# A change to a kernel

A Trainium2 kernel in Tile. Each change is traced through the code before it is run; then its result is given, and at the end why.

## The inputs

From the reference program:

~~~python
D_MODEL = 1024
BATCH = 1
SEQ = 256
DEPTH = 2
GRID_W = 64
CTX_LEN = 256
MIX_WIDTH = D_MODEL
F_WIDTH = D_MODEL // 4
F_GROUPS = 4
F_GROUP_DIM = F_WIDTH // F_GROUPS
ATT_WIDTH = D_MODEL // 2
ATT_HEADS = 4
V_DIM = ATT_WIDTH // ATT_HEADS
QK_DIM = V_DIM // 2
ATT_SCALE = QK_DIM ** -0.5
Q_BLOCK = 128
ROPE_HALF = QK_DIM // 2
ROPE_FREQS = ROPE_HALF // 2
ROPE_BASE = 10000.0
LRU_WIDTH = D_MODEL // 4
LRU_BLOCKS = 4
LRU_BLOCK_DIM = LRU_WIDTH // LRU_BLOCKS
LRU_C = 8.0
CONV_W = 4
CONV_LEFT = (CONV_W - 1) // 2
Q_OFF = F_WIDTH
K_OFF = Q_OFF + ATT_HEADS * 2 * QK_DIM
V_OFF = K_OFF + ATT_HEADS * 2 * QK_DIM
Y_OFF = V_OFF + ATT_WIDTH
R_OFF = Y_OFF + LRU_WIDTH
IN_WIDTH = R_OFF + LRU_WIDTH
N_GROUPS = 4
EXPERTS_PER_GROUP = 8
N_EXPERTS = N_GROUPS * EXPERTS_PER_GROUP
TOP_K = 2
D_EXPERT = D_MODEL // 2
MOE_BLOCK = 256
N_MOD = 6
EPS = 1e-6
kernel_name = 'hybrid_fourier_diffattn_rglru_hmoe_dit'
~~~

The reference program's inputs, by name, type and shape:

~~~text
x: float32 [1, 256, 1024]
c: float32 [1, 1024]
ctx: float32 [1, 256, 1024]
c_ctx: float32 [1024]
w_mod: float32 [2, 1024, 6144]
b_mod: float32 [2, 6144]
norm1_g: float32 [2, 1024]
norm2_g: float32 [2, 1024]
w_in: float32 [2, 1024, 2304]
q_norm_g: float32 [2, 64]
k_norm_g: float32 [2, 64]
lambda_q1: float32 [2, 64]
lambda_k1: float32 [2, 64]
lambda_q2: float32 [2, 64]
lambda_k2: float32 [2, 64]
subln_g: float32 [2, 128]
conv_w: float32 [2, 4, 256]
conv_b: float32 [2, 256]
gate_a_w: float32 [2, 2, 4, 64, 64]
gate_a_b: float32 [2, 2, 256]
gate_x_w: float32 [2, 2, 4, 64, 64]
gate_x_b: float32 [2, 2, 256]
lru_lambda: float32 [2, 2, 256]
w_out: float32 [2, 1024, 1024]
w_group: float32 [2, 1024, 4]
b_group: float32 [2, 4]
w_router: float32 [2, 1024, 32]
b_router: float32 [2, 32]
w1: float32 [2, 32, 1024, 512]
w3: float32 [2, 32, 1024, 512]
w2: float32 [2, 32, 512, 1024]
~~~

## The kernel

This version passes the check below. Parts that the changes do not touch are left out, as marked.

~~~python
# ... lines 1 to 5 stand in the diff
from concourse._compat import with_exitstack
FT = mybir.dt.float32
FR = mybir.dt.float32r
BF = mybir.dt.bfloat16
I32 = mybir.dt.int32
AF = mybir.ActivationFunctionType
OP = mybir.AluOpType
AX = mybir.AxisListType
ET = mybir.EngineType
D = 1024
LAYERS = 2
NE = 32
EPS = 1e-6
CAP = 64
N_S = 18
N_W = 12
IDENT, SELCOL, UTRI, ONES, IOTA, T32, T4, THR, NEGH, ENDA = (
    0, 128, 224, 352, 480, 544, 576, 580, 587, 619)
DFTD, CT, ST, COS, SIN, ENDB = 0, 256, 768, 1280, 1408, 1536
CV_C, CV_N1, CV_CW, CV_CB, CV_GA, CV_GX, CV_LAM, CV_SUB, CV_BM, CV_END = 0, 16, 32, 48, 52, 60, 68, 76, 78, 110
@with_exitstack
def tile_backbone(
    ctx: ExitStack,
    tc: tile.TileContext,
    x: bass.AP,
    xc: bass.AP,
    w_mod: bass.AP,
    b_rows: bass.AP,
    norm2_g: bass.AP,
    w_in: bass.AP,
    qk_g: bass.AP,
    lamv: bass.AP,
    gates: bass.AP,
    w_out: bass.AP,
# ... lines 40 to 44 left out
    chan: bass.AP,
    const_a: bass.AP,
    const_b: bass.AP,
    out: bass.AP,
# ... lines 49 to 51 left out
):
    nc = tc.nc
    dbg = dbg or {}
    V, A, G, PE, SP = nc.vector, nc.scalar, nc.gpsimd, nc.tensor, nc.sync
    pp = ctx.enter_context(tc.tile_pool(name="persist", bufs=1))
    sp = ctx.enter_context(tc.tile_pool(name="slots", bufs=N_S))
# ... lines 58 to 64 stand in the diff
        return wp.tile([128, 512], dt, name="w", tag="w")
    def PS():
        return qp.tile([128, 512], FT, name="ps", tag="ps")
    def tiny(shape, tag, bufs=2, dt=FT):
        return tp.tile(shape, dt, name=tag, tag=tag, bufs=bufs)
    def f(ap):
        return ap.bitcast(FT)
    def v3(ap, b):
        return ap.rearrange("p (a b) -> p a b", b=b)
    def mm(o, l, r, start, stop):
        PE.matmul(o, l, r, start=start, stop=stop)
# ... lines 76 to 79 left out
    ca = pp.tile([128, ENDA], FT, name="ca")
# ... lines 81 to 91 left out
    def rpow(o, a, n):
        G.tensor_tensor(out=o, in0=a, in1=negh[:, 0:n], op=OP.pow)
# ... lines 94 to 96 left out
    def issue(n):
        while state["issued"] < min(n, len(stream)):
            key, src, kk = stream[state["issued"]]
            t = S()
            dst = t[:, 0:2048].rearrange("p (k f) -> p k f", k=kk)
# ... lines 102 to 106 left out
        while key not in loaded:
# ... lines 108 to 111 left out
    def ahead(n):
        issue(min(state["used"] + n, state["lim"]))
    def kp(ap):
        return ap.rearrange("(k p) f -> p k f", p=128)
    def s_mod(l, n):
        for h in range(2):
            stream.append((("mod", l, n, h), kp(w_mod[l, h * 512:(h + 1) * 512, n * 512:(n + 1) * 512]), 4))
    def s_in(l, a, n, name, hs=(0, 1)):
        if n == 512:
            for h in hs:
                stream.append((("in", l, name, h), kp(w_in[l, h * 512:(h + 1) * 512, a:a + 512]), 4))
        else:
            stream.append((("in", l, name, 0), kp(w_in[l, :, a:a + n]), 8))
    def s_out(l):
        for c in range(2):
            cs = slice(c * 512, (c + 1) * 512)
            stream.append((("out", l, c, 0), [kp(w_out[l, 0:256, cs]), kp(w_out[l, 768:1024, cs])], 4))
            stream.append((("out", l, c, 1), kp(w_out[l, 256:768, cs]), 4))
    def s_exp(l, e):
        for h in range(2):
            stream.append((("w1", l, e, h), kp(w1[l, e, h * 512:(h + 1) * 512, :]), 4))
# ... lines 133 to 141 stand in the diff
    s_in(0, 0, 256, "f")
    s_mod(0, 3)
    s_mod(0, 1)
# ... lines 145 to 153 stand in the diff
        s_exp(0, e)
    first_1 = len(stream)
    s_in(1, 1792, 512, "ry")
# ... lines 157 to 162 stand in the diff
    ahead(9)
    lv = W()
    A.dma_start(lv[:, 0:512].rearrange("p (l v d) -> p l v d", l=2, v=4),
                lamv[None].to_broadcast([128, 2, 4, 64]))
    bm = pp.tile([128, 512], FT, name="bm")
    A.dma_start(bm, b_rows)
    ps = PS()
    PE.transpose(ps[:, 0:CV_END], ch[0:CV_END, :], ident[0:CV_END, 0:CV_END])
    V.tensor_copy(cv, ps[:, 0:CV_END])
    utri = pp.tile([128, 128], BF, name="utri")
    ones = pp.tile([128, 128], BF, name="ones")
    V.tensor_copy(utri, ca[:, UTRI:UTRI + 128])
    V.tensor_copy(ones, ca[:, ONES:ONES + 128])
# ... lines 176 to 178 left out
    cond = pp.tile([128, 8, 32], FT, name="cond")
# ... lines 180 to 185 left out
    def small_terms():
        V.tensor_scalar(hb, cvs(CV_GA, 16), 0.5, None, op0=OP.mult)
        la = tiny([128, 8], "la", 1)
        lb = tiny([128, 8], "lb", 1)
        lc = tiny([128, 8], "lc", 1)
        lam8 = cvs(CV_LAM, 8)
        V.tensor_scalar(la, lam8, -1.0, None, op0=OP.mult)
        V.tensor_tensor(out=lb, in0=la, in1=lam8, op=OP.min)
        A.activation(lb, lb, AF.Exp)
        V.tensor_scalar(lc, lb, 2.0, None, op0=OP.add)
        V.reciprocal(lc, lc)
        V.tensor_mul(lb, lb, lc)
        V.tensor_mul(lc, lb, lb)
        pol = tiny([128, 8], "pol", 1)
        V.tensor_scalar(pol, lc, 1.0 / 17, 1.0 / 15, op0=OP.mult, op1=OP.add)
        for m in (13, 11, 9, 7, 5, 3, 1):
            V.tensor_mul(pol, pol, lc)
            V.tensor_scalar(pol, pol, 1.0 / m, None, op0=OP.add)
        V.tensor_mul(pol, pol, lb)
        V.tensor_scalar(la, la, 0.0, 4.0, op0=OP.max, op1=OP.mult)
        V.scalar_tensor_tensor(sp4, pol, 8.0, la, op0=OP.mult, op1=OP.add)
        lvv = lv.rearrange("p (l m t d) -> p (l m) t d", l=2, m=2, t=2)
        lpr = W()
        lprv = lpr[:, 0:256].rearrange("p (a d) -> p a d", d=64)
        V.tensor_mul(lprv, lvv[:, :, 0, :], lvv[:, :, 1, :])
        ls = tiny([128, 4], "ls", 1)
        V.reduce_sum(ls, lprv, axis=AX.X)
        A.activation(ls, ls, AF.Exp)
        lam_init = [0.8 - 0.6 * math.exp(-0.3 * l) for l in range(LAYERS)]
        for l in range(LAYERS):
            V.tensor_sub(lam[:, l:l + 1], ls[:, 2 * l:2 * l + 1], ls[:, 2 * l + 1:2 * l + 2])
            V.tensor_scalar(lam[:, l:l + 1], lam[:, l:l + 1], lam_init[l], -1.0, op0=OP.add, op1=OP.mult)
            V.tensor_scalar(subg[:, l:l + 1], cvs(CV_SUB + l, 1), 1.0 - lam_init[l], None, op0=OP.mult)
# ... lines 219 to 225 stand in the diff
            mm(pb, self[:, col:col + 1].to_broadcast([128, 128]), e, j == 0, j == 1)
    def run(g, n=99):
        for _ in range(n):
            if next(g, run) is run:
# ... lines 230 to 242 stand in the diff
            e = W()
            A.copy(e, ps)
        else:
            e = W(FR), W(FR)
# ... lines 247 to 266 stand in the diff
        V.tensor_sub(e[1], acc, f(e[0]))
        yield
# ... lines 269 to 281 stand in the diff
                mm(pc[:, 2 * j:2 * j + 96], e[:, j * 128:(j + 1) * 128], ca[:, SELCOL:SELCOL + 96], True, True)
            yield
            which, h = n // 2, n % 2
            dst = ab1[l][:, which, h * 4:(h + 1) * 4, :]
            b = cvs(CV_BM + 16 * l + 8 * which + 4 * h, 4)
            V.tensor_tensor(out=dst, in0=pc[:, 0:8].rearrange("p (a c) -> p a c", c=2),
                            in1=b[:, :, None].to_broadcast([128, 4, 2]), op=OP.add)
            if which == 1:
                g1 = cvs(CV_N1 + 8 * l + 4 * h, 4)
# ... lines 291 to 344 stand in the diff
        return ss, rs
    def stats(tt, junk, ss, rs):
        A.activation(junk, xres[:, tt], AF.Square, accum_out=ss[:, tt:tt + 1])
        G.tensor_scalar(ss[:, tt:tt + 1], ss[:, tt:tt + 1], 1.0 / D, EPS, op0=OP.mult, op1=OP.add)
        rpow(rs[:, tt:tt + 1], ss[:, tt:tt + 1], 1)
    def norm1(l):
        xn = [S(), S()]
        ss, rs = rstd_of(4, "n1")
        for tt in range(4):
            o = xn[tt // 2][:, (tt % 2) * D:(tt % 2 + 1) * D]
            stats(tt, o, ss, rs)
            V.tensor_scalar(o, xres[:, tt], rs[:, tt:tt + 1], None, op0=OP.mult)
        return xn
    def xpose(xn, d):
        ps = PS()
        for tt in range(4):
            a = (tt % 2) * D + d * 128
            PE.transpose(ps[:, tt * 128:(tt + 1) * 128], xn[tt // 2][:, a:a + 128], ident)
        return ps
    def hmake(l, src, d, hh, hl):
        t = W()
        for c in range(2):
            cs = slice((1 - c) * 256, (2 - c) * 256)
            A.activation(t[:, cs], src[:, cs], AF.Identity, bias=ab1[l][:, 0, d, c:c + 1], scale=ab1[l][:, 1, d, c:c + 1])
        o = slice((d % 4) * 512, (d % 4 + 1) * 512)
        V.tensor_copy(hh[d // 4][:, o], t)
        V.tensor_sub(hl[d // 4][:, o], t, f(hh[d // 4][:, o]))
    def split(src, n=512):
# ... lines 373 to 376 left out
    def win(l, name, n, hh, hl, outs):
        per = 4 if n == 512 else 8
        t, ws = [None], {}
        def prep(k):
            if k in ws or k > 7:
                return
            if k % per == 0:
                t[0] = take(("in", l, name, k // per))
                ahead(LOOK_MIX)
            src = t[0][:, (k % per) * n:(k % per + 1) * n]
            if n == 512:
                ws[k] = split(src)
            else:
                w = W(FR)
                ws[k] = w[:, 0:n], w[:, n:2 * n]
                A.copy(ws[k][0], src)
                G.tensor_sub(ws[k][1], src, f(ws[k][0]))
        def step(k, part=None):
            prep(k)
            wh, wl = ws[k]
            a = hh[k // 4][:, (k % 4) * 512:(k % 4 + 1) * 512]
            b = hl[k // 4][:, (k % 4) * 512:(k % 4 + 1) * 512]
            for o, first, i, ts in outs[slice(*part) if part else slice(0, 4)]:
                cs = slice(i * 128, (i + 1) * 128)
                if first:
                    mm(o, wh[:, cs], a[:, ts], k == 0, False)
                    mm(o, wh[:, cs], b[:, ts], False, False)
                    mm(o, wl[:, cs], a[:, ts], False, k == 7)
                else:
                    mm(o, a[:, cs], wh[:, 0:n], k == 0, False)
                    mm(o, b[:, cs], wh[:, 0:n], False, False)
                    mm(o, a[:, cs], wl[:, 0:n], False, k == 7)
        step.prep = prep
        return step
    def mixer(l):
        last = l == LAYERS - 1
# ... lines 413 to 418 stand in the diff
        sg = cb[:, ENDB + 256:ENDB + 512].rearrange("p (i j d) -> p i j d", i=2, j=2)
        def rope_tables(i):
            for j in range(2):
                V.tensor_mul(cg[:, i, j], cb[:, COS + j * 64:COS + (j + 1) * 64], qkg[:, i])
                gsw = qkg[:, i].rearrange("p (h s e) -> p h s e", h=2, s=2)
                sn = cb[:, SIN + j * 64:SIN + (j + 1) * 64].rearrange("p (h s e) -> p h s e", h=2, s=2)
# ... lines 425 to 479 stand in the diff
            u = pr[h].rearrange("p (s t) -> p s t", s=2)
            o = xr[:, h * 512:(h + 1) * 512].rearrange("p (s t) -> p s t", s=2)
            cw = CV_CW + 8 * l + h
            V.tensor_scalar(o, u, cvs(cw + 2, 1), cvs(CV_CB + 2 * l + h, 1), op0=OP.mult, op1=OP.add)
# ... lines 484 to 498 stand in the diff
        def lru_load(h):
            gw = W()
            A.dma_start(gw.rearrange("p (g d o) -> p g d o", g=2, d=2), gates[l, h])
            lru[h] = S(), S(), gw
        def lru_gates(h, d):
            s1, s2, gw = lru[h]
# ... lines 505 to 507 left out
            pa, pi = PS(), PS()
            mm(pa, gw[:, d * 128:(d + 1) * 128], xh, True, True)
            mm(pi, gw[:, 256 + d * 128:256 + (d + 1) * 128], xh, True, True)
# ... lines 511 to 523 left out
        def lru_rest(h):
            s1, s2, _ = lru.pop(h)
# ... lines 526 to 528 left out
            yield
            fwd, bwd = s2[:, 0:512], s2[:, 512:1024]
            V.tensor_tensor_scan(fwd, s1[:, 0:512], s1[:, 1024:1536], 0.0, op0=OP.mult, op1=OP.add)
            for c0, first in ((512, 0.0), (768, bwd[:, 0:1])):
                c = slice(c0, c0 + 256)
                V.tensor_tensor_scan(s2[:, c][:, ::-1], s1[:, c][:, ::-1], s1[:, 1024 + c0:1280 + c0][:, ::-1], first,
                                     op0=OP.mult, op1=OP.add)
            yield
            t = s2[:, 1024:1536]
            V.tensor_add(t[:, tok], fwd[:, tok], bwd[:, tok])
            V.scalar_tensor_tensor(t[:, tok], yg[:, h * 512:(h + 1) * 512][:, tok], 0.5, t[:, tok], op0=OP.mult, op1=OP.mult)
            tap(f"rec{l}{h}", t)
# ... lines 541 to 573 stand in the diff
                PE.transpose(pt[:, h * 128:(h + 1) * 128], o[:, h * 128:(h + 1) * 128], ident)
            if i == 1:
                A.copy(v3(kt, 512)[:, :, tt * 128:(tt + 1) * 128], v3(pt, 128))
# ... lines 577 to 642 stand in the diff
            po = fb[j]
            o = po[:, s * 256:(s + 1) * 256]
# ... lines 645 to 651 stand in the diff
                yield
                t = W()
                V.tensor_copy(t[:, tok], po[:, tok])
                tap(f"four{l}{j}", t)
                yield
                yield from parts_of(j, t)
        class Step:
            def __init__(self, qt, h):
# ... lines 660 to 666 stand in the diff
                    ps = PS()
                    mm(ps[:, 0:nk], qz[m][:, q], kt[:, h * 512:h * 512 + nk], True, True)
                    self.ps.append(ps)
                    V.reduce_max(self.mx[:, m:m + 1], ps[:, 0:nk], axis=AX.X)
                V.tensor_scalar(self.mx, self.mx, -0.125, None, op0=OP.mult)
            def exps(self):
                self.p = [W(), W()]
                self.rr = tiny([128, 2], "rr", 4)
                for m in range(2):
                    A.activation(self.p[m][:, 0:self.nk], self.ps[m][:, 0:self.nk], AF.Exp, bias=self.mx[:, m:m + 1],
                                 scale=0.125, accum_out=self.rr[:, m:m + 1])
            def mix(self):
# ... lines 679 to 686 left out
            def turn(self):
                nk, p = self.nk, self.p
                pt = PS()
# ... lines 690 to 699 left out
        def att_rms(qt):
# ... lines 701 to 703 left out
            ss = tiny([128, 4], "as", 2)
            V.reduce_sum(ss, v3(sq, 128), axis=AX.X)
            V.tensor_mul(ss, ss, i)
            V.tensor_mul(ss, ss, i)
            V.tensor_scalar(ss, ss, 1.0 / 128, EPS, op0=OP.mult, op1=OP.add)
            fs = tiny([128, 4], "af", 2)
            rpow(fs, ss, 4)
            return sq, fs
        def att_norm(qt, sq, fs):
            V.tensor_mul(fs, fs, ir[qt])
            V.tensor_tensor(out=v3(sq, 128), in0=v3(po[qt], 128), in1=fs[:, :, None].to_broadcast([128, 4, 128]), op=OP.mult)
        def att_out(qt, sq):
            pt = PS()
            for h in range(4):
                PE.transpose(pt[:, h * 128:(h + 1) * 128], sq[:, h * 128:(h + 1) * 128], ident)
# ... lines 719 to 726 stand in the diff
        n = len(seq)
# ... lines 728 to 745 stand in the diff
        for h in range(2):
            for d in range(2):
                at((h if last else 1 + 4 * h + d), lru_gates, h, d)
            at((3 + h) if last else 5 + 4 * h, lru_rest, h)
        lru_load(0)
        if last:
# ... lines 752 to 762 stand in the diff
            if j:
                steps[j - 1].turn()
            if j < n:
                steps[j].exps()
            active += [fn() for fn in todo[j]]
            advance()
            if norms:
                att_norm(*norms[0])
                outs.append(norms.pop(0)[0:2])
            elif outs:
                att_out(*outs.pop(0))
            if j < n:
                steps[j].mix()
            if j:
                steps[j - 1].av()
                if j % 4 == 0:
                    norms.append((seq[j - 1][0],) + att_rms(seq[j - 1][0]))
            if j == 4 and not last:
                lru_load(1)
            advance()
        while active:
# ... lines 784 to 794 stand in the diff
        nt = len(tts)
        r = {"tts": tts, "nt": nt}
        wg = W()
        G.memset(wg[:, 288:352], 0.0)
        A.dma_start(wg[:, 0:288].rearrange("p (k f) -> p k f", f=36), kp(w_gr[l]))
        bg = tiny([128, 36], "bg", 1)
        A.dma_start(bg, b_gr[l:l + 1].to_broadcast([128, 36]))
        s1h, s1l = [S(FR), S(FR)], [S(FR), S(FR)]
        ss = tiny([128, 4, 2], "n2s", 2)
        rs = tiny([128, 4], "n2r", 2)
        def square(i, c):
            j = W()
            A.activation(j, xres[:, tts[i], c * 512:(c + 1) * 512], AF.Square, accum_out=ss[:, i, c:c + 1])
        def gsl(i, c):
# ... lines 809 to 815 stand in the diff
            mm(p, mixh[b][:, a], wl, False, kk == 7)
        def src(c, kk):
            return raw[c][kk // 4][:, kk % 4 * 512:(kk % 4 + 1) * 512]
        ws = dict(enumerate(pre))
        pw = [PS() for _ in range(nt)]
        for kk in range(8):
            if kk == 1:
                last_out()
            for j in range(2, min(kk + 3, 8)):
                if j >= kk and j not in ws:
                    ws[j] = split(src(0, j))
            o = slice(kk % 4 * 512, (kk % 4 + 1) * 512)
# ... lines 828 to 832 left out
        for i, tt in enumerate(tts):
# ... lines 834 to 837 left out
        hh = [S(FR) for _ in range(nt // 2)]
        hl = [S(FR) for _ in range(nt // 2)]
# ... lines 840 to 860 left out
        def stage_c(i):
# ... lines 862 to 864 left out
            for b in range(2):
                pt = PS()
# ... lines 867 to 905 left out
        V.tensor_tensor(out=lg, in0=pl[:, 0:nt * 96].rearrange("p (t f) -> p t f", f=96)[:, :, 0:36],
                        in1=bg[:, None, :].to_broadcast([128, nt, 36]), op=OP.add)
        gl = lg[:, :, 0:4]
        c1 = [scratch(nt) for i in range(8)]
# ... lines 910 to 915 left out
        V.reduce_max(c1[0], gl, axis=AX.X)
        V.tensor_tensor(out=g4, in0=gl, in1=b3(c1[0], 4), op=OP.is_equal)
        V.tensor_tensor(out=g4, in0=g4, in1=t4, op=OP.mult)
        V.reduce_max(c1[1], g4, axis=AX.X)
        V.tensor_tensor(out=g4, in0=g4, in1=b3(c1[1], 4), op=OP.is_equal)
        V.tensor_scalar(g4, g4, 1e30, -1e30, op0=OP.mult, op1=OP.add)
        em = scratch(nt, 32)
        V.tensor_tensor(out=em.rearrange("p t (g e) -> p t g e", g=4), in0=lg[:, :, 4:36].rearrange("p t (g e) -> p t g e", g=4),
                        in1=g4[:, :, :, None].to_broadcast([128, nt, 4, 8]), op=OP.add)
        oh = [scratch(nt, 32) for i in range(2)]
# ... lines 926 to 936 left out
        pr = PS()
# ... lines 938 to 981 left out
    def moe(l, r, n_exp=NE):
        tts, nt, hh, hl = r["tts"], r["nt"], r["hh"], r["hl"]
# ... lines 984 to 989 left out
            o = tp.tile([128, 4, 2, 3, 64], FR, name="oh", tag="oh", bufs=1)
# ... lines 991 to 997 left out
        def gather(g):
            o = ohs[g]
            xt = S()
            for dd in range(4):
                ps = PS()
# ... lines 1003 to 1029 left out
        def onehot_t(p):
            o = ohs[p // 2]
            res = []
            for q in range(2):
                pt = PS()
                for i in range(nt):
                    src = o[:, i, p % 2].rearrange("p b s -> p (b s)")[:, 64 * q:64 * q + 128]
# ... lines 1037 to 1069 left out
        def combine(ot, ys, end=False):
            for n in range(2 * nt):
                h, i = (n % 2, n // 2) if end else (n // nt, n % nt)
                tt = tts[i]
                ps = PS()
# ... lines 1075 to 1083 left out
        def overflow(e, wa, wb_, wd):
            v = nc.values_load(r["nbi"][0:1, e:e + 1], min_val=0, max_val=nt * 128 // CAP - 1)
            with tc.If(v > 0):
                rc = tiny([128, 4], "rc", 1)
                V.tensor_copy(rc[:, 0:nt], r["rm3"][:, :, e // 2, e % 2])
                with tc.For_i(0, v, 1):
                    o, ot, y0, y1 = [W(FR) for _ in range(4)]
                    s0, s1 = W(), W()
                    pa, pb = PS(), PS()
# ... lines 1093 to 1138 left out
        for p in range(n_exp // 2):
            px, py = None, None
            sh = tiny([128, 512], "sh", 1)
            for q in range(2):
# ... lines 1143 to 1148 left out
                xt = xts[g]
# ... lines 1150 to 1160 left out
                ht = hid_t(e, sh, PS())
                if q == 0:
                    px, py = PS(), PS()
                    down(ht, wt_["w2"], px[0:64, :], py[64:128, :])
                else:
                    down(ht, wt_["w2"], px[64:128, :], py[0:64, :])
                overflow(e, wt_["w1"], wt_["w3"], wt_["w2"])
                ahead(LOOK)
# ... lines 1169 to 1178 stand in the diff
            ahead(8)
            moe(l, r, n_exp)
        tap(f"x{l}", xres)
        state["lim"] = 1 << 30
def constants(np):
    a = np.zeros((128, ENDA), np.float32)
    i = np.arange(128)
    a[:, IDENT:IDENT + 128] = np.eye(128)
    a[i % 32 == 0, SELCOL] = 1
    a[i % 32 == 1, SELCOL + 1] = 1
    a[:, UTRI:UTRI + 128] = i[:, None] < i[None]
    a[:, ONES:ONES + 128] = 1
    a[:, IOTA:IOTA + 64] = np.arange(1, 65)
    a[:, T32:T32 + 32] = 32 - np.arange(32)
    a[:, T4:T4 + 4] = 4 - np.arange(4)
    a[:, THR:THR + 7] = 64 * np.arange(1, 8)
    a[:, NEGH:NEGH + 32] = -0.5
    b = np.zeros((128, ENDB), np.float32)
    j = np.arange(64)
    ang = 2 * np.pi * ((j[:, None] * j[None]) % 64) / 64
    for g in range(2):
        s = slice(g * 64, g * 64 + 64)
        b[s, DFTD + g * 64:DFTD + g * 64 + 64] = np.cos(ang)
        b[s, DFTD + 128 + g * 64:DFTD + 128 + g * 64 + 64] = np.sin(ang)
    t = np.arange(256)
    ang = 2 * np.pi * ((t[:, None] * t[None]) % 256) / 256
# ... lines 1205 to 1208 left out
    for k in range(2):
        tok = k * 128 + i
# ... lines 1211 to 1218 left out
def arrays_of(inputs):
    import numpy as np
    g = {k: np.ascontiguousarray(v) for k, v in inputs.items()}
    ca, cb = constants(np)
# ... lines 1223 to 1243 left out
def kernel(**inputs):
# ... lines 1245 to 1249 left out
    for name, a in arrays_of(inputs).items():
        a = np.ascontiguousarray(a)
        arrays[f"in_{name}"] = a
        args.append(nc.dram_tensor(f"in_{name}", a.shape, mybir.dt.from_np(a.dtype), kind="ExternalInput").ap())
    for i, (shape, dtype) in enumerate(_OUTS):
        args.append(nc.dram_tensor(f"out_{i}", shape, mybir.dt.from_np(np.dtype(dtype)), kind="ExternalOutput").ap())
# ... lines 1256 to 1259 left out
~~~

## The check

Each version is built for the chip and then run in the instruction-level simulator with its race detector on. The run must end, and the outputs must be finite and agree with the reference within bounds. A version can fail by a data race, a semaphore race, a deadlock, NaN or inf, wrong values, a read of memory that it has not written, or a refusal by the build. The simulator fills memory that was never written with NaN and refuses most reads of bytes that still belong to an earlier tile. Tile gives a tile its slot at its first write; tiles of one tag take their slots in the order in which the code first writes them, while other ready work may be reordered; a deadlock over slots is found when the kernel is built.

## Change 1, to the kernel above

~~~diff
--- before.py
+++ after.py
@@ -1,5 +1,5 @@
 import math
-from contextlib import ExitStack, nullcontext
+from contextlib import ExitStack
 import concourse.bass as bass
 import concourse.tile as tile
 from concourse import mybir
@@ -58,7 +58,6 @@
     wp = ctx.enter_context(tc.tile_pool(name="work", bufs=N_W))
     tp = ctx.enter_context(tc.tile_pool(name="tiny", bufs=1))
     qp = ctx.enter_context(tc.tile_pool(name="psum", bufs=8, space=bass.MemoryType.PSUM))
-    dp = ctx.enter_context(tc.tile_pool(name="dram", bufs=1, space=bass.MemoryType.DRAM))
     def S(dt=FT):
         return sp.tile([128, 2048], dt, name="s", tag="s")
     def W(dt=FT):
@@ -133,9 +132,10 @@
             stream.append((("w3", l, e, h), kp(w3[l, e, h * 512:(h + 1) * 512, :]), 4))
         for h in range(2):
             stream.append((("w2", l, e, h), kp(w2[l, e, h * 256:(h + 1) * 256, :]), 2))
-    plan = {"k": [(0, 1, 4), (0, 1, 5)], "q": [(0, 1, 6), (1, 1, 2)], "v": [(1, 1, 3), (0, 1, 7)],
-            "att": [(1, 1, 0), (1, 1, 8), (1, 1, 1), (1, 1, 9), (1, 0, 4), (1, 1, 10), (1, 0, 5), (1, 1, 11), (1, 0, 6),
-                    (1, 0, 7), (1, 0, 8), (1, 0, 9), (1, 0, 10), (1, 0, 11)]}
+    plan = {("k", 0): [(1, 1, 0)], ("q", 0): [(1, 1, 1)], ("v", 0): [(1, 1, 2), (1, 1, 3)],
+            ("att", 0): [(1, 0, n) for n in range(4, 12)],
+            ("k", 1): [(0, 1, 4)], ("q", 1): [(0, 1, 5)], ("v", 1): [(0, 1, 6), (0, 1, 7)],
+            ("att", 1): [(1, 1, n) for n in range(8, 12)]}
     s_mod(0, 2)
     s_mod(0, 0)
     s_in(0, 1792, 512, "ry", (0,))
@@ -145,9 +145,9 @@
     s_in(0, 1792, 512, "ry", (1,))
     for name, a in (("k", 768), ("q", 256), ("v", 1280)):
         s_in(0, a, 512, name)
-        for _, l, n in plan[name]:
+        for _, l, n in plan[name, 0]:
             s_mod(l, n)
-    for _, l, n in plan["att"]:
+    for _, l, n in plan["att", 0]:
         s_mod(l, n)
     s_out(0)
     for e in range(n_exp):
@@ -157,6 +157,10 @@
     s_in(1, 0, 256, "f")
     for name, a in (("k", 768), ("q", 256), ("v", 1280)):
         s_in(1, a, 512, name)
+        for _, l, n in plan[name, 1]:
+            s_mod(l, n)
+    for _, l, n in plan["att", 1]:
+        s_mod(l, n)
     s_out(1)
     for e in range(n_exp):
         s_exp(1, e)
@@ -219,7 +223,6 @@
         tap("sp4", sp4)
         tap("lam", lam)
     ab1 = [pp.tile([128, 2, 8, 2], FT, name=f"ab1_{l}") for l in range(LAYERS)]
-    mrow = dp.tile([4, D], FT, name="mrow")
     bc = {}
     def bcast(pb, col, parts):
         for j, e in enumerate(parts):
@@ -230,13 +233,14 @@
                 return
     def mod_pe(l, n):
         t = [take(("mod", l, n, 0)), take(("mod", l, n, 1))]
+        g = norm2_row(l, n)
         ps = PS()
         if n >= 4:
             r = l * 8 + n - 4
             mm(ps[0:32, :], ident[:, r:r + 1].to_broadcast([128, 32]), bm, True, False)
         for k in range(8):
-            g = 32 * (k % 4)
-            mm(ps[g:g + 32, :], cond[:, k, :], t[k // 4][:, (k % 4) * 512:(k % 4 + 1) * 512],
+            q = 32 * (k % 4)
+            mm(ps[q:q + 32, :], cond[:, k, :], t[k // 4][:, (k % 4) * 512:(k % 4 + 1) * 512],
                k < 4 and not (n >= 4 and k == 0), k >= 4)
         yield
         if n < 4:
@@ -247,20 +251,22 @@
             A.copy(e[0], ps)
             V.tensor_sub(e[1], ps, f(e[0]))
         yield
-        yield from mod_rows(l, n, e)
+        yield from mod_rows(l, n, e, g)
     def mod_chunk(l, n):
         g = mod_pe(l, n)
         run(g, 2)
         return lambda: run(g)
     def mod_vec(l, n):
         t = [take(("mod", l, n, 0)), take(("mod", l, n, 1))]
+        g = norm2_row(l, n)
         acc = W()
         r = l * 8 + n - 4
         V.tensor_scalar(acc, bm, ident[:, r:r + 1], None, op0=OP.mult)
         for k in range(8):
             w = t[k // 4][:, (k % 4) * 512:(k % 4 + 1) * 512]
             V.scalar_tensor_tensor(acc, w, cond[:, k, 0:1], acc, op0=OP.mult, op1=OP.add)
-        yield
+            if k % 3 == 2:
+                yield
         e = W(FR), W(FR)
         A.copy(e[0], acc)
         yield
@@ -269,13 +275,16 @@
         pb = PS()
         bcast(pb, 2, e)
         yield
-        A.copy(acc[0:1, :], pb[0:1, :])
-        mod_store(l, n, acc)
+        mod_evac(l, n, 0, pb, g)
     def mod_of(spec):
         return mod_pe(*spec[1:]) if spec[0] == 1 else mod_vec(*spec[1:])
-    def mod_store(l, n, t):
-        A.dma_start(mrow[(n - 4) // 2:(n - 4) // 2 + 1, (n % 2) * 512:(n % 2 + 1) * 512], t[0:1, :])
-    def mod_rows(l, n, e):
+    def norm2_row(l, n):
+        if n // 2 != 4:
+            return None
+        g = W()
+        A.dma_start(g, norm2_g[l:l + 1, n % 2 * 512:(n % 2 + 1) * 512].to_broadcast([128, 512]))
+        return g
+    def mod_rows(l, n, e, g):
         if n < 4:
             pc = PS()
             for j in range(4):
@@ -291,54 +300,25 @@
                 V.tensor_scalar(dst, dst, 1.0, None, op0=OP.add)
                 V.tensor_tensor(out=dst, in0=dst, in1=g1[:, :, None].to_broadcast([128, 4, 2]), op=OP.mult)
             return
-        which, h = (n - 4) // 2, n % 2
         for c in range(2 if l == 0 else 1):
             pb = PS()
             bcast(pb, c, e)
             yield
+            mod_evac(l, n, c, pb, g)
+            yield
+    def mod_evac(l, n, c, src, g):
+        which, h = (n - 4) // 2, n % 2
+        if which not in bc:
             if l == 0:
-                if which not in bc:
-                    bc[which] = S()
-                dst = bc[which][:, c * D + h * 512:c * D + (h + 1) * 512]
-                mod_evac(l, which, h, dst, pb)
+                bc[which] = S()
             else:
-                r = W()
-                A.copy(r[0:1, :], pb[0:1, :])
-                mod_store(l, n, r)
-            yield
-    n2 = {}
-    def load_n2(l):
-        n2[l] = [W(), W()]
-        for h in range(2):
-            A.dma_start(n2[l][h], norm2_g[l:l + 1, h * 512:(h + 1) * 512].to_broadcast([128, 512]))
-    def mod_evac(l, which, h, dst, src):
+                t = S()
+                bc[which], bc[which + 1] = t[:, 0:D], t[:, D:2 * D]
+        dst = bc[which][:, c * D + h * 512:c * D + (h + 1) * 512]
         if which == 2:
-            if l not in n2:
-                load_n2(l)
-            V.scalar_tensor_tensor(dst, src, 1.0, n2[l][h], op0=OP.add, op1=OP.mult)
+            V.scalar_tensor_tensor(dst, src, 1.0, g, op0=OP.add, op1=OP.mult)
         else:
             A.copy(dst, src)
-    def mod_reload(l):
-        load_n2(l)
-        for which in range(4):
-            if which % 2 == 0:
-                both = S()
-            t = both[:, (which % 2) * D:(which % 2 + 1) * D]
-            bc[which] = t
-            A.dma_start(t, mrow[which:which + 1, :].to_broadcast([128, D]))
-            if which == 2:
-                for h in range(2):
-                    V.scalar_tensor_tensor(t[:, h * 512:(h + 1) * 512], t[:, h * 512:(h + 1) * 512], 1.0, n2[l][h],
-                                           op0=OP.add, op1=OP.mult)
-    def pairs_of(fl):
-        st = []
-        def go(i):
-            if st:
-                run(st.pop())
-            if i < len(fl):
-                st.append(mod_of(fl[i]))
-                run(st[0], 2 if fl[i][0] == 1 else 1)
-        return go
     def rstd_of(tts, tag):
         ss = tiny([128, 4], tag + "s", 2)
         rs = tiny([128, 4], tag + "r", 2)
@@ -413,6 +393,14 @@
         tok = slice(256, 512) if last else slice(0, 512)
         qts = (2, 3) if last else (0, 1, 2, 3)
         nt = len(qts)
+        tw, t0 = nt * 128, qts[0]
+        def halves(dt=FT):
+            if not last:
+                return S(dt), S(dt)
+            t = S(dt)
+            return t[:, 0:D], t[:, D:2 * D]
+        def qsl(ap, tt):
+            return v3(ap, tw)[:, :, (tt - t0) * 128:(tt - t0 + 1) * 128]
         cb = S()
         qkg = tiny([128, 2, 64], "qkg", 1)
         cg = cb[:, ENDB:ENDB + 256].rearrange("p (i j d) -> p i j d", i=2, j=2)
@@ -425,55 +413,54 @@
                 so = sg[:, i, j].rearrange("p (h s e) -> p h s e", h=2, s=2)
                 for s in range(2):
                     V.tensor_mul(so[:, :, s], sn[:, :, s], gsw[:, :, 1 - s])
-        with tc.manual_schedule():
-            xn = norm1(l)
-            hh, hl = [S(FR), S(FR)], [S(FR), S(FR)]
-            if l == 0:
-                px = [xpose(xn, d) for d in range(4)]
-                xt = S()
-                for d in range(4, 8):
-                    ps = xpose(xn, d)
-                    (V.tensor_copy if d % 2 else A.copy)(xt[:, (d - 4) * 512:(d - 3) * 512], ps)
-                mod_chunk(0, 2)()
-                mod_chunk(0, 0)()
+        xn = norm1(l)
+        hh, hl = [S(FR), S(FR)], [S(FR), S(FR)]
+        if l == 0:
+            px = [xpose(xn, d) for d in range(4)]
+            xt = S()
+            for d in range(4, 8):
+                ps = xpose(xn, d)
+                (V.tensor_copy if d % 2 else A.copy)(xt[:, (d - 4) * 512:(d - 3) * 512], ps)
+            mod_chunk(0, 2)()
+            mod_chunk(0, 0)()
+        else:
+            px = {d: xpose(xn, d) for d in range(2)}
+        py = [PS(), PS()]
+        pr = [PS(), PS()]
+        pf = [None, None]
+        ry = win(l, "ry", 512, hh, hl,
+                 [(py[0][:, tok], True, 0, tok), (py[1][:, tok], True, 1, tok),
+                  (pr[0], True, 2, slice(0, 512)), (pr[1], True, 3, slice(0, 512))])
+        A.dma_start(qkg, qk_g[l:l + 1].to_broadcast([128, 2, 64]))
+        ry.prep(0)
+        fouts = []
+        fw = win(l, "f", 256, hh, hl, fouts)
+        for d in range(8):
+            hmake(l, px[d] if l or d < 4 else xt[:, (d - 4) * 512:(d - 3) * 512], d, hh, hl)
+            if l and d < 6:
+                px[d + 2] = xpose(xn, d + 2)
+            if d == 0:
+                pf = [PS(), PS()]
+                fouts += [(pf[j][:, tok], True, j, tok) for j in range(2)]
+            fw.prep(d)
+            if d == 0:
+                SP.dma_start(cb[:, 0:ENDB], const_b)
+            if l == 0 and d == 2:
+                small_terms()
+            if d in (5, 6):
+                rope_tables(6 - d)
+            ry.prep(d + 1)
+            if l == 0 and d == 3:
+                c3 = mod_chunk(0, 3)
+                fw(3)
+                c3()
+                c1 = mod_chunk(0, 1)
+                ry(3, (0, 2))
+                c1()
+                ry(3, (2, 4))
             else:
-                px = {d: xpose(xn, d) for d in range(2)}
-            py = [PS(), PS()]
-            pr = [PS(), PS()]
-            pf = [None, None]
-            ry = win(l, "ry", 512, hh, hl,
-                     [(py[0][:, tok], True, 0, tok), (py[1][:, tok], True, 1, tok),
-                      (pr[0], True, 2, slice(0, 512)), (pr[1], True, 3, slice(0, 512))])
-            A.dma_start(qkg, qk_g[l:l + 1].to_broadcast([128, 2, 64]))
-            ry.prep(0)
-            fouts = []
-            fw = win(l, "f", 256, hh, hl, fouts)
-            for d in range(8):
-                hmake(l, px[d] if l or d < 4 else xt[:, (d - 4) * 512:(d - 3) * 512], d, hh, hl)
-                if l and d < 6:
-                    px[d + 2] = xpose(xn, d + 2)
-                if d == 0:
-                    pf = [PS(), PS()]
-                    fouts += [(pf[j][:, tok], True, j, tok) for j in range(2)]
-                fw.prep(d)
-                if d == 0:
-                    SP.dma_start(cb[:, 0:ENDB], const_b)
-                if l == 0 and d == 2:
-                    small_terms()
-                if d in (5, 6):
-                    rope_tables(6 - d)
-                ry.prep(d + 1)
-                if l == 0 and d == 3:
-                    c3 = mod_chunk(0, 3)
-                    fw(3)
-                    c3()
-                    c1 = mod_chunk(0, 1)
-                    ry(3, (0, 2))
-                    c1()
-                    ry(3, (2, 4))
-                else:
-                    fw(d)
-                    ry(d)
+                fw(d)
+                ry(d)
         xr = S()
         yg = xr[:, 1024:2048]
         def conv(h):
@@ -484,15 +471,20 @@
             V.scalar_tensor_tensor(o[:, :, 1:], u[:, :, :-1], cvs(cw, 1), o[:, :, 1:], op0=OP.mult, op1=OP.add)
             V.scalar_tensor_tensor(o[:, :, :-1], u[:, :, 1:], cvs(cw + 4, 1), o[:, :, :-1], op0=OP.mult, op1=OP.add)
             V.scalar_tensor_tensor(o[:, :, :-2], u[:, :, 2:], cvs(cw + 6, 1), o[:, :, :-2], op0=OP.mult, op1=OP.add)
-        def gelu(h):
-            yo = yg[:, h * 512:(h + 1) * 512]
+        def conv_gelu(h):
             y2 = W()
             A.activation(y2[:, tok], py[h][:, tok], AF.Square)
+            conv(h)
+            yield
+            yo = yg[:, h * 512:(h + 1) * 512]
             V.tensor_scalar(y2[:, tok], y2[:, tok], 0.044715, 1.0, op0=OP.mult, op1=OP.add)
             V.tensor_mul(y2[:, tok], y2[:, tok], py[h][:, tok])
+            yield
             A.activation(y2[:, tok], y2[:, tok], AF.Tanh, scale=math.sqrt(2.0 / math.pi))
+            yield
             V.scalar_tensor_tensor(yo[:, tok], y2[:, tok], 1.0, py[h][:, tok], op0=OP.add, op1=OP.mult)
-        uf = [W(), W()]
+        ufz = S()
+        uf = ufz[:, 0:512], ufz[:, 512:D]
         for j in range(2):
             A.copy(uf[j][:, tok], pf[j][:, tok])
         lru = {}
@@ -541,33 +533,37 @@
             yield
             yield from parts_of(2 + h, t)
         def parts_of(i, t):
-            o = slice(i * 512, (i + 1) * 512)
-            A.copy(mixh[1][:, o][:, tok], t[:, tok])
-            yield
-            G.tensor_sub(mixl[1][:, o][:, tok], t[:, tok], f(mixh[1][:, o][:, tok]))
+            o = slice(i * tw, (i + 1) * tw)
+            A.copy(mixh[1][:, o], t[:, tok])
+            yield
+            G.tensor_sub(mixl[1][:, o], t[:, tok], f(mixh[1][:, o]))
         def qk_post(i, tt, ps):
             pv = ps.rearrange("p (a d) -> p a d", d=64)
             kn = W()
             A.activation(kn, ps, AF.Square)
+            yield
             ss = tiny([128, 8], "qs", 3)
             V.reduce_sum(ss, v3(kn, 64), axis=AX.X)
             V.tensor_scalar(ss, ss, 1.0 / 64, EPS, op0=OP.mult, op1=OP.add)
             rs = tiny([128, 8], "qr", 3)
             rpow(rs, ss, 8)
+            yield
             V.tensor_tensor(out=v3(kn, 64), in0=pv, in1=rs[:, :, None].to_broadcast([128, 8, 64]), op=OP.mult)
             if tt < 2:
                 V.tensor_tensor(out=v3(kn, 64), in0=v3(kn, 64), in1=qkg[:, i][:, None, :].to_broadcast([128, 8, 64]), op=OP.mult)
-                return kn
-            o, t2 = W(), W()
-            V.tensor_tensor(out=v3(o, 64), in0=v3(kn, 64), in1=cg[:, i, tt - 2][:, None, :].to_broadcast([128, 8, 64]), op=OP.mult)
-            kv = kn.rearrange("p (a h s e) -> p a h s e", a=8, h=2, s=2)
-            tv = t2.rearrange("p (a h s e) -> p a h s e", a=8, h=2, s=2)
-            sv = sg[:, i, tt - 2].rearrange("p (h s e) -> p h s e", h=2, s=2)
-            for s in range(2):
-                V.tensor_tensor(out=tv[:, :, :, s], in0=kv[:, :, :, 1 - s],
-                                in1=sv[:, None, :, s].to_broadcast([128, 8, 2, 16]), op=OP.mult)
-            V.tensor_add(o, o, t2)
-            return o
+                o = kn
+            else:
+                o, t2 = W(), W()
+                V.tensor_tensor(out=v3(o, 64), in0=v3(kn, 64), in1=cg[:, i, tt - 2][:, None, :].to_broadcast([128, 8, 64]), op=OP.mult)
+                kv = kn.rearrange("p (a h s e) -> p a h s e", a=8, h=2, s=2)
+                tv = t2.rearrange("p (a h s e) -> p a h s e", a=8, h=2, s=2)
+                sv = sg[:, i, tt - 2].rearrange("p (h s e) -> p h s e", h=2, s=2)
+                for s in range(2):
+                    V.tensor_tensor(out=tv[:, :, :, s], in0=kv[:, :, :, 1 - s],
+                                    in1=sv[:, None, :, s].to_broadcast([128, 8, 2, 16]), op=OP.mult)
+                V.tensor_add(o, o, t2)
+            yield
+            qk_transpose(i, tt, o)
         def qk_transpose(i, tt, o):
             pt = PS()
             for h in range(4):
@@ -577,66 +573,56 @@
             else:
                 for m in range(2):
                     r = slice(64 * m, 64 * m + 64)
-                    (A.copy if m else V.tensor_copy)(v3(qz[m], 512)[r, :, tt * 128:(tt + 1) * 128], v3(pt, 128)[r])
+                    (A.copy if m else V.tensor_copy)(qsl(qz[m], tt)[r], v3(pt, 128)[r])
+        def four_a(tt):
+            pz = PS()
+            for j in range(2):
+                mm(pz[:, j * 256:(j + 1) * 256], uf[j][:, tt * 128:(tt + 1) * 128], cb[:, DFTD:DFTD + 256], True, True)
+            yield
+            A.copy(zz[:, (tt - t0) * 512:(tt - t0 + 1) * 512], pz)
+        active = []
+        def advance():
+            for g in list(active):
+                if next(g, run) is run:
+                    active.remove(g)
         kt, vt = S(), S()
         pk = [PS() for _ in range(4)]
         kw = win(l, "k", 512, hh, hl, [(pk[tt], False, tt, None) for tt in range(4)])
-        pl_ = plan if l == 0 else {"k": [], "q": [], "v": [], "att": []}
-        gk, gq, gv = [pairs_of(pl_[n]) for n in "kqv"]
-        for k in range(8):
-            kw.prep(k)
-            kw.prep(k + 1)
-            kw(k)
-            if k in (0, 2):
-                conv(k // 2)
-            if k in (1, 3):
-                gelu(k // 2)
-            if k in (2, 4, 6):
-                gk((k - 2) // 2)
-        qz = [S(), S()]
-        for m in range(2):
-            G.memset(qz[m][64 * (1 - m):64 * (2 - m), :], 0.0)
+        qz = halves()
+        def phase(w, name, start):
+            mods = dict(zip(AT[name], plan[name, l]))
+            w.prep(0)
+            w.prep(1)
+            for k in range(8):
+                w(k, (0, 2))
+                active.extend(start(k))
+                if k in mods:
+                    active.append(mod_of(mods[k]))
+                advance()
+                w(k, (2, 4))
+                w.prep(k + 2)
+                if name == "k" and k in (4, 5):
+                    m = k - 4
+                    G.memset(qz[m][64 * (1 - m):64 * (2 - m), :], 0.0)
+                advance()
+            while active:
+                advance()
+        phase(kw, "k", lambda k: [conv_gelu(k)] if k < 2 else [])
         pq = [PS() for _ in range(nt)]
         qw = win(l, "q", 512, hh, hl, [(pq[i], False, tt, None) for i, tt in enumerate(qts)])
-        ko = {}
-        for k in range(8):
-            qw.prep(k)
-            qw.prep(k + 1)
-            qw(k)
-            if k < 4:
-                ko[k] = qk_post(1, k, pk[k])
-            if k in (2, 4, 6):
-                gq((k - 2) // 2)
-            if 2 <= k < 6:
-                qk_transpose(1, k - 2, ko.pop(k - 2))
+        phase(qw, "q", lambda k: [qk_post(1, k, pk[k])] if k < 4 else [])
         pv_ = [PS() for _ in range(4)]
         vw = win(l, "v", 512, hh, hl, [(pv_[tt], False, tt, None) for tt in range(4)])
-        for k in range(8):
-            vw.prep(k)
-            vw.prep(k + 1)
-            vw(k)
-            if k < nt:
-                ko[k] = qk_post(0, qts[k], pq[k])
-            if k in (2, 4, 6):
-                gv((k - 2) // 2)
-            if 2 <= k < 2 + nt:
-                qk_transpose(0, qts[k - 2], ko.pop(k - 2))
+        zz = ufz[:, D:2 * D] if last else S()
+        phase(vw, "v", lambda k: ([qk_post(0, qts[k], pq[k])] if k < nt else []) +
+              ([four_a(qts[k - 2])] if 2 <= k < 2 + nt else []))
         for tt in range(4):
             (A.copy if tt % 2 else V.tensor_copy)(vt[:, tt * 512:(tt + 1) * 512], pv_[tt])
         tap(f"kt{l}", kt)
         tap(f"qz{l}", qz[0])
         tap(f"vt{l}", vt)
-        mixh, mixl = [S(FR), S(FR)], [S(FR), S(FR)]
-        zz = S()
-        att_block = ExitStack()
-        att_block.enter_context(tc.manual_schedule())
+        mixh, mixl = halves(FR), halves(FR)
         fb = {}
-        def four_a(tt):
-            pz = PS()
-            for j in range(2):
-                mm(pz[:, j * 256:(j + 1) * 256], uf[j][:, tt * 128:(tt + 1) * 128], cb[:, DFTD:DFTD + 256], True, True)
-            yield
-            A.copy(zz[:, tt * 512:(tt + 1) * 512], pz)
         def four_b(j, s):
             if j not in fb:
                 fb[j] = PS()
@@ -645,7 +631,7 @@
             i = 0
             for t in range(2):
                 for q, base in ((0, CT), (1, ST)):
-                    a = (2 * s + t) * 512 + j * 256 + q * 128
+                    a = (2 * s + t - t0) * 512 + j * 256 + q * 128
                     mm(o, zz[:, a:a + 128], cb[:, base + t * 256:base + (t + 1) * 256], i == 0, i == 3)
                     i += 1
             if s == 1:
@@ -660,7 +646,7 @@
                 self.qt, self.h, self.nk = qt, h, 256 if qt < 2 else 512
             def scores(self):
                 nk, h, qt = self.nk, self.h, self.qt
-                q = slice(h * 512 + qt * 128, h * 512 + (qt + 1) * 128)
+                q = slice(h * tw + (qt - t0) * 128, h * tw + (qt - t0 + 1) * 128)
                 self.ps = []
                 self.mx = tiny([128, 2], "mx", 4)
                 for m in range(2):
@@ -719,8 +705,7 @@
             t = W()
             A.activation(t, pt, AF.Identity, scale=subg[:, l:l + 1])
             tap(f"att{l}{qt}", t)
-            oh = v3(mixh[0], 512)[:, :, qt * 128:(qt + 1) * 128]
-            ol = v3(mixl[0], 512)[:, :, qt * 128:(qt + 1) * 128]
+            oh, ol = qsl(mixh[0], qt), qsl(mixl[0], qt)
             V.tensor_copy(oh, v3(t, 128))
             G.tensor_sub(ol, v3(t, 128), f(oh))
         seq = [(qt, h) for qt in qts for h in range(4)]
@@ -728,18 +713,15 @@
         todo = [[] for _ in range(n + 1)]
         def at(i, fn, *a):
             todo[i].append(lambda: fn(*a))
-        if l == 0:
-            def mods(i):
-                g = mod_of(plan["att"][i])
-                next(g)
-                ahead(LOOK_ATT)
-                yield
-                yield from g
-            for i in range(len(plan["att"])):
-                at(i, mods, i)
+        def mods(i):
+            g = mod_of(plan["att", l][i])
+            next(g)
             ahead(LOOK_ATT)
-        for i, tt in enumerate(qts):
-            at(i, four_a, tt)
+            yield
+            yield from g
+        for i in range(len(plan["att", l])):
+            at(AT["att"][i], mods, i)
+        ahead(LOOK_ATT)
         for j in range(2):
             for s in ((1,) if last else (0, 1)):
                 at((2 + j) if last else 4 + 2 * j + s, four_b, j, s)
@@ -752,11 +734,7 @@
             lru_load(1)
         po, ir = {}, {}
         steps = [Step(*x) for x in seq]
-        norms, outs, active = [], [], []
-        def advance():
-            for g in list(active):
-                if next(g, run) is run:
-                    active.remove(g)
+        norms, outs = [], []
         for j in range(n + 1):
             if j < n:
                 steps[j].scores()
@@ -784,11 +762,8 @@
             advance()
         att_norm(*norms[0])
         outs = norms[0][0:2]
-        if l:
-            mod_reload(l)
         raw = [[take(("out", l, c, b)) for b in range(2)] for c in range(2)]
         pre = [split(raw[0][0][:, k * 512:(k + 1) * 512]) for k in range(2)]
-        att_block.close()
         return mixh, mixl, raw, pre, lambda: att_out(*outs)
     def proj_prep(l, mixh, mixl, raw, pre, last_out):
         tts = (2, 3) if l == LAYERS - 1 else (0, 1, 2, 3)
@@ -809,7 +784,7 @@
             a = (D if tts[i] < 2 else 0) + c * 512
             return slice(a, a + 512)
         def prods(p, i, kk, wh, wl):
-            a = slice(kk % 4 * 512 + tts[i] * 128, kk % 4 * 512 + (tts[i] + 1) * 128)
+            a = slice((kk % 4 * nt + i) * 128, (kk % 4 * nt + i + 1) * 128)
             b = 1 - kk // 4
             mm(p, mixh[b][:, a], wh, kk == 0, False)
             mm(p, mixl[b][:, a], wh, False, False)
@@ -1169,10 +1144,12 @@
             prev = (ots.pop(p), [parts(px), parts(py)])
         combine(*prev, True)
     LOOK, LOOK_MIX, LOOK_ATT = 11, 5, 5
+    AT = {"k": (3, 5), "q": (2, 4), "v": (3, 5), "att": list(range(16))}
     state["lim"] = first_1 + 5
     for l in range(LAYERS):
-        mix = mixer(l)
+        bc.clear()
         with tc.manual_schedule():
+            mix = mixer(l)
             r = proj_prep(l, *mix)
             if stop == "mix0":
                 break
~~~

### Trace

1. Hunks in order.
 - Import and pool: `nullcontext`, DRAM pool `dp` and `mrow` go.
 - `plan` is keyed by (name, layer). Layer 1's rows n=4..11 move into layer 1's stream.
 - `mod_pe`/`mod_vec`: gain `g = norm2_row(l, n)`, a W tile for n=8,9.
 - `mod_evac` writes `bc` directly (S tag). `mod_store`, `mod_reload`, `load_n2` and `pairs_of` go.
 - `mixer`: `tw`, `t0`, `halves`, `qsl`. `uf` moves from two W to one S, `ufz`.
 - `conv_gelu` and `qk_post` become generators run by `phase`. `four_a` moves into phase v.
 - Attention: mods at steps `AT["att"]`, `prods` re-indexed, the whole mixer under `tc.manual_schedule()`.

2. Does every row reach `bc`? Layer 0 does n=4..11 in attention. Layer 1 does 4 in k, 5 in q, 6 and 7 in v, 8..11 in attention. With l=1, which=0 makes `t` and sets `bc[0]`, `bc[1]`; which=2 sets `bc[2]`, `bc[3]`. Layer 1 writes only c=0, and `gsl` gives offset `c*512` for tts 2,3. `bc.clear()` precedes each layer. The bytes match.

3. Do the removed DRAM waits matter? `mrow` was written by `A.dma_start` and read back. Both ends are gone and `bc` is now ordinary SBUF tracked by Tile, so no ordering is lost.

4. Layer 1 indices: tw=256, t0=2. `qsl(qz[m], 3)` is columns 128..255 of each 256 block, and scores read `h*256 + 128`. `parts_of` writes `i*256`; `prods` reads `(kk%4*2+i)*128`, the same place. `zz` there is `ufz[:, D:2D]`: `four_a(2)` writes 0..511, `four_a(3)` 512..1023, and `four_b` with s=1 reads `(2+t-2)*512`. In layer 0, nt=4 and t0=0 reproduce the old offsets. `qz` is memset in rows `64*(1-m)` and copied in rows `64*m`, so no unwritten bytes are read.

5. New operands: `V.scalar_tensor_tensor(dst, src, 1.0, g, ...)` has one PSUM input and one SBUF input, legal because the Trainium skill lets a VectorE instruction take at most one tensor from PSUM. `G.tensor_sub` and `G.memset` see SBUF only.

6. PSUM in phase k: at `w(0)` live banks are py 2, pr 2, pk 4 = 8; pf was copied to `ufz`. `conv_gelu(1)` ends at k=2's second advance and the first mod opens at k=3. Fits.

7. PSUM in phase q: pk 4 + pq 4 = 8 at k=0. `qk_post(1,0)` last reads `pk[0]` at k=1's first advance; its `pt` opens at the second. The mod at k=2 opens after `post1` has finished with `pk[1]`. Phase v, k=2: pv 4, pq[2], pq[3], `pz`, then `pt` = 8. At k=3: pv 4, pq[3], `pz`, mod `ps`, `pt` = 8. Exactly full, never over.

8. W in phase q, k=3: ws 4, `kn`/`o`/`t2` 3, next `kn` 1, mod 1 to 3. At most 11 of 12.

9. S in phase v, layer 0, k=2: xr, hh 2, hl 2, cb, kt, qz 2, ufz = 10; the win tile 1; prefetch up to 5; `zz` 1: 17 of 18. Holds.

10. S in attention, layer 0. Does placing mods at 0..7 fit? Each layer 0 mod runs: matmul; e; bcast c0; evac c0; bcast c1; evac c1, one per advance, two advances per step. So mod n=4 at j=0 makes `bc[0]` at j=1, n=6 makes `bc[1]` at j=3, n=8 makes `bc[2]` at j=5, n=10 makes `bc[3]` at j=7. In the old plan `(1,0,4)` stood at index 4 and `(1,0,6)` at index 8, so only `bc[0]` existed at j=6.

11. Live S at the end of j=6, new code: xr, cb, kt, qz 2, zz, vt = 7. `lru_rest(0)` starts at j=5 and its `t` is a slice of s2, read by `parts_of` until j=7: 1. `lru_gates(1,0)` from j=5 brings s1, s2 of h=1: 2. `mixh[1]`, `mixl[1]` come from the `four_b(0,1)` chain: 2. `att_out` at j=6 brings `mixh[0]`, `mixl[0]`: 2. bc 3. Sum 17, before any prefetched weight.

12. `mods` calls `ahead(LOOK_ATT)` with 5 after each take, so up to five untaken stream tiles hold S slots, taken in code order: 22 against 18. The old placing gives 15 + 5 = 20 by the same count, though it passed. The count is therefore too high by at least two, and the excess lies in lines left out (`take`, `issue`, the body of `lru_gates`). What stands is the difference: two more slots at the old peak.

13. W at j=6, new: mods 5 and 6 hold `e` pairs: 4. `g` for n=8 and n=9 (mods at j=4,5): 2. `p` pair 2, `gw` 1, plus copies in `turn` (left out), `four` t and `sq`. This approaches or passes 12. The old j=6 held about three fewer, since `load_n2` came only with n=8 at j=10, after the `four_b` and lru work. Tighter in both pools.

14. Could a late slot merely wait? Under `manual_schedule` engine order follows the code. `bc[2]` and `mixh[0]` would need slots that free at j=7 (`zz`, `cb`, s2), whose last readers come later in the code. If the peak passes 18, the wait cannot end.

15. PSUM at j=6: three mod banks, fb[1], pa, pi, `po`, `att_out` pt = 8; the old code met the same set at j=6. At j=5 the sum is 7. It fits.

16. Weighing: names, indices, dtypes and PSUM close. The remaining risk is slots in layer 0 attention, where layer 0's four `bc` tiles now overlap lru, `zz`, `cb` and mix tiles, with `g` and `e` crowding W. The printed lines leave the absolute sum uncertain, but the growth of two S and about three W at an already full point makes a slot deadlock the likeliest first failure, found at the build.

Verdict before the run: it deadlocks (chance of passing: 42 in 100).

### Result

The version deadlocked.

~~~text
DeadlockException: Deadlock detected!
Tile s_1674 (needed by I-1675, InstDMACopy from kernel.py::102) is waiting for a slot of tag 's' (without tag= or offset=, a tile's tag is its name) of pool 'slots' (bufs=18); all of that tag's slots are held by s_1000, s_124, s_1266, s_1280, s_1364, s_1481, s_1528, s_1554, s_1555, s_1597, s_1599, s_1622, s_1672, s_574, s_578, s_579, s_584, s_585.
If the tiles on a line above must be live at the same time, raise bufs= for their tag or give some of them another tag.
  line 1233, in kernel: with tile.TileContext(nc) as tc:
~~~

## Trying a fix

Steps 10 to 14 found this. The message's `s_1674` is likely the sixth mod's prefetch at `j` = 6. Of 18 holders, likely `s_1364`, `s_1481`, `s_1622` are `bc`, and `s_1528`, `s_1597`, `s_1599`, `s_1672` untaken weights. The repair delays `bc` and shortens prefetch.

~~~diff
--- before.py
+++ after.py
@@ -721,5 +721,5 @@
             yield from g
         for i in range(len(plan["att", l])):
-            at(AT["att"][i], mods, i)
+            at(AT["att"][i] + (0 if last else 6), mods, i)
         ahead(LOOK_ATT)
         for j in range(2):
@@ -1144,5 +1144,5 @@
             prev = (ots.pop(p), [parts(px), parts(py)])
         combine(*prev, True)
-    LOOK, LOOK_MIX, LOOK_ATT = 11, 5, 5
+    LOOK, LOOK_MIX, LOOK_ATT = 11, 5, 3
     AT = {"k": (3, 5), "q": (2, 4), "v": (3, 5), "att": list(range(16))}
     state["lim"] = first_1 + 5
~~~

Layer 0 mods now start at 6 to 13, so `bc[0]` is first written late in `j` = 7, after `zz`, `cb` and the first s2 end. At `j` = 6 the count is 7 + 1 + 2 + 4 + 3 = 17 of 18. Layer 1 keeps 0 to 3 and reaches about 17. The work pool is the main risk: `g` tiles overlap two `e` pairs near `j` = 10, and left-out lines hide its total. Chance of passing: 62 in 100.

The patched version passed the check.

The run confirms that the build gets past the shortage and that the check passes; the patched version was not run on a chip. The patch cures the fault. It gives up six steps of early start for layer 0's attention mods and two prefetched tiles in both layers. The later starts in the `at` call and the shorter `LOOK_ATT` ran together, so neither is proven alone. "sixth mod's prefetch": the mod at `j` = 6 is the seventh, n=10.

## Why change 1 failed

The deciding rule comes from the check's description: tiles of one tag are first written in code order, so a later `s` tile cannot take a slot ahead of a waiting weight. The slots of `zz`, `cb` and the first `s2` have their last readers at `j` = 7, and that work most likely stands behind first writes such as those of `mixl[1]` and `mixh[0]`, which themselves wait behind the weight. This part is inferred, since the message names holders and not their readers, and some lines are left out. Before the change, (1, 0, 4) and (1, 0, 6) stood at indices 4 and 8 of the attention plan. Only `bc[0]` existed at j=6, so that step's prefetch fitted.

On a chip. The build stops while the instructions are being ordered, so no program exists and nothing reaches a chip.

The trace in hindsight. The trace's verdict was right. Steps 10 and 11 decided it: early mods add two `bc` tiles at j=6.

Step 12, "the excess lies in lines left out", is false. Step 11 counted the end of j=6, but `ahead` runs in that step's first `advance()`, before `mixl[1]`, `mixh[0]` and `mixl[0]` are written: 14 + 5 = 19 in the failing version, 12 + 5 = 17 at that point in the passing kernel. At the same point the patched version needs 11 + 3 = 14, and 17 by the end of the step.

Step 14, "`bc[2]` and `mixh[0]` would need slots", is wrong for `bc[2]`: it likely holds a slot already, and the waiter is a weight tile. "If the peak passes 18, the wait cannot end" is too strong, and so is step 12's inference that the count must be too high because the old placing passed. By the same count the passing kernel needs 20 by the end of j=6, and its late tiles likely just wait for slots that free later.

Step 13's total for the work pool leaned on left-out lines. The message concerns only `s`, so the failing run does not settle it; the patched version passed with the later placing. Step 9 was not contradicted: the build got past phase v.

To carry over. When work that creates long-lived tiles is moved earlier among prefetches of the same tag, count the live tiles at each prefetch call in code order, including the whole lookahead, and check that no slot it needs is released only by work queued behind a later first write.
